# A change to a kernel

A Trainium2 kernel in Tile. Each change is traced through the code before it is run; then its result is given, and at the end why.

## The inputs

From the reference program:

~~~python
D_MODEL = 1024
BATCH = 1
SEQ = 1024
DEPTH = 2
N_MIXERS = 2
EXPAND = 2
D_INNER = EXPAND * D_MODEL
A_CHUNK = 128
A_GROUPS = 8
A_GROUP_DIM = D_INNER // A_GROUPS
B_HEADDIM = 64
B_HEADS = D_INNER // B_HEADDIM
B_GROUPS = 8
B_HEADS_PER_GROUP = B_HEADS // B_GROUPS
B_STATE = 128
B_CONV = 4
B_CHUNK = 128
B_GN = B_GROUPS * B_STATE
B_CONV_DIM = D_INNER + 2 * B_GN
B_IN_DIM = D_INNER + B_CONV_DIM + B_HEADS
N_A_LAYERS = (DEPTH + 1) // N_MIXERS
N_B_LAYERS = DEPTH // N_MIXERS
NORM_EPS = 1e-6
LN_EPS = 1e-5
kernel_name = "hybrid_sgu_ssd_interleaved"
_drawn_inputs = setup_inputs
def setup_inputs(seed: int = 0) -> dict:
    key = jax.random.key(seed)
    ks = jax.random.split(key, 20)
    f32 = jnp.float32
    nA, nB = N_A_LAYERS, N_B_LAYERS
    x = jax.random.normal(ks[0], (BATCH, SEQ, D_MODEL), f32)
    norm_w = 1.0 + 0.02 * jax.random.normal(ks[1], (DEPTH, D_MODEL), f32)
    final_norm_w = 1.0 + 0.02 * jax.random.normal(ks[2], (D_MODEL,), f32)
    a_w_in = jax.random.normal(ks[3], (nA, D_MODEL, 3 * D_INNER), f32) * D_MODEL ** -0.5
    a_ln_w = 1.0 + 0.02 * jax.random.normal(ks[4], (nA, D_INNER), f32)
    a_ln_b = 0.02 * jax.random.normal(ks[5], (nA, D_INNER), f32)
    a_w_s = jax.random.normal(ks[6], (nA, A_GROUPS, A_CHUNK, A_CHUNK), f32) * A_CHUNK ** -0.5
    a_b_s = 1.0 + 0.1 * jax.random.normal(ks[7], (nA, A_GROUPS, A_CHUNK), f32)
    a_w_out = jax.random.normal(ks[8], (nA, D_INNER, D_MODEL), f32) * D_INNER ** -0.5
    b_w_in = jax.random.normal(ks[9], (nB, D_MODEL, B_IN_DIM), f32) * D_MODEL ** -0.5
    b_conv_w = jax.random.normal(ks[10], (nB, B_CONV, B_CONV_DIM), f32) * B_CONV ** -0.5
    b_conv_b = 0.02 * jax.random.normal(ks[11], (nB, B_CONV_DIM), f32)
    dt0 = jnp.exp(jax.random.uniform(ks[12], (nB, B_HEADS), f32, np.log(1e-3), np.log(1e-1)))
    b_dt_bias = dt0 + jnp.log(-jnp.expm1(-dt0))
    b_a_log = jnp.log(jax.random.uniform(ks[13], (nB, B_HEADS), f32, 1.0, 16.0))
    b_d_skip = 1.0 + 0.1 * jax.random.normal(ks[14], (nB, B_HEADS), f32)
    b_norm_w = 1.0 + 0.02 * jax.random.normal(ks[15], (nB, D_INNER), f32)
    b_w_out = jax.random.normal(ks[16], (nB, D_INNER, D_MODEL), f32) * D_INNER ** -0.5
    return {"x": x, "norm_w": norm_w, "final_norm_w": final_norm_w,
            "a_w_in": a_w_in, "a_ln_w": a_ln_w, "a_ln_b": a_ln_b, "a_w_s": a_w_s, "a_b_s": a_b_s,
            "a_w_out": a_w_out,
            "b_w_in": b_w_in, "b_conv_w": b_conv_w, "b_conv_b": b_conv_b, "b_dt_bias": b_dt_bias,
            "b_a_log": b_a_log, "b_d_skip": b_d_skip, "b_norm_w": b_norm_w, "b_w_out": b_w_out}
def setup_inputs(seed=0):
    import zlib
    import numpy as np
    out = dict(_drawn_inputs(seed))
    spreads = {}
    factors = {'final_norm_w': 2.783,
     'a_ln_w': 7.191,
     'a_ln_b': 6.761,
     'b_conv_b': 3.19,
     'b_norm_w': 4.342}
    for name, (base, spread) in spreads.items():
        noise = np.random.default_rng([zlib.crc32(name.encode()), seed]).standard_normal(out[name].shape)
        drawn = base * np.exp(spread * noise) if base else spread * noise
        out[name] = __import__('jax').numpy.asarray(drawn.astype(out[name].dtype))
    for name, factor in factors.items():
        out[name] = (out[name] * factor).astype(out[name].dtype)
    return out
~~~

## The kernel

This version passes the check below. Parts that the changes do not touch are left out, as marked.

~~~python
from contextlib import ExitStack, nullcontext
import concourse.bass as bass
import concourse.tile as tile
from concourse import mybir
from concourse.masks import make_identity
from concourse._compat import with_exitstack
F32 = mybir.dt.float32
F32R = mybir.dt.float32r
AF = mybir.ActivationFunctionType
ALU = mybir.AluOpType
PSUM = bass.MemoryType.PSUM
DRAM = bass.MemoryType.DRAM
P = 128
T = 1024
D = 1024
DI = 2048
NT = T // P
KD = D // P
KI = DI // P
G = 8
NH = 32
NORM_EPS = 1e-6
LN_EPS = 1e-5
# ... lines 24 to 46 left out
):
# ... lines 48 to 52 left out
    cst = ctx.enter_context(tc.tile_pool(name="cst", bufs=1))
    sb = ctx.enter_context(tc.tile_pool(name="sb", bufs=1))
    psum = ExitStack()
    ctx.enter_context(psum)
    ps = [psum.enter_context(tc.tile_pool(name="ps", bufs=1, space=PSUM))]
    dr = ctx.enter_context(tc.tile_pool(name="dr", bufs=1, space=DRAM))
    def s8(shape, name, dt=F32):
        return sb.tile(shape, dt, name=name, tag="s8", bufs=16)
    def q4(shape, name):
        return sb.tile(shape, F32, name=name, tag="q4", bufs=6)
    def k2(shape, name, dt=F32):
        return sb.tile(shape, dt, name=name, tag="k2", bufs=3)
    def k1(shape, name):
        return sb.tile(shape, F32, name=name, tag="k1", bufs=3)
    def tiny(shape, name):
        return sb.tile(shape, F32, name=name, tag="tiny", bufs=8)
    def wr(shape, name="wr"):
        return sb.tile(shape, F32, name=name, tag="wr", bufs=4)
    def wh(shape):
        return sb.tile(shape, F32R, name="wh", tag="wh", bufs=3)
    def wl(shape):
        return sb.tile(shape, F32R, name="wl", tag="wl", bufs=3)
    def acc(name):
        return ps[0].tile([P, 512], F32, name=name, tag="acc", bufs=2 * ACC2)
    def acc2(name):
        return ps[0].tile([P, 2, 512], F32, name=name, tag="acc2", bufs=ACC2)
    def sm(name):
        return ps[0].tile([P, 512], F32, name=name, tag="sm", bufs=8 - 2 * ACC2)
    def new_psum(name):
        psum.close()
        ps[0] = psum.enter_context(tc.tile_pool(name=name, bufs=1, space=PSUM))
    def split(hi, lo, src, eng=None):
        nc.scalar.copy(out=hi, in_=src)
        return (eng or nc.vector).tensor_tensor(out=lo, in0=src, in1=hi.bitcast(F32), op=ALU.subtract)
    def load_w(srcs, kt, name):
        n = sum(s.shape[1] for s in srcs)
        raw = wr([P, kt, n])
        o = 0
        for s in srcs:
            w = s.shape[1]
            nc.sync.dma_start(out=raw[:, :, o:o + w], in_=s.rearrange("(k p) n -> p k n", p=P))
            o += w
        hi, lo = wh([P, kt, n]), wl([P, kt, n])
        split(hi, lo, raw)
        return hi, lo
    def mm3(o, l, r, start, stop, more=False):
        kw = dict(skip_group_check=more)
        nc.tensor.matmul(out=o, lhsT=l[0], rhs=r[0], start=start, stop=False, **kw)
        nc.tensor.matmul(out=o, lhsT=l[0], rhs=r[1], start=False, stop=False, **kw)
        nc.tensor.matmul(out=o, lhsT=l[1], rhs=r[0], start=False, stop=stop, **kw)
    def rsqrt_a(v, n, rows=P):
        r = tiny([P, 8], "rr")[:rows, :n]
        nc.gpsimd.tensor_tensor(r, v, mhalf[:rows, :n], ALU.pow)
        return r
    def rsqrt_b(dst, v, r, n, rows=P):
        u = tiny([P, 8], "ru")[:rows, :n]
        if n == 1:
            nc.vector.scalar_tensor_tensor(u, r, v, r, ALU.mult, ALU.mult)
        else:
            nc.vector.tensor_tensor(u, r, r, ALU.mult)
            nc.vector.tensor_tensor(u, u, v, ALU.mult)
        nc.vector.tensor_scalar(u, u, -0.5, 1.5, ALU.mult, ALU.add)
        nc.vector.tensor_tensor(dst, r, u, ALU.mult)
    def rsqrt(dst, src, scale, eps, n, rows=P):
        v = tiny([P, 8], "rv")[:rows, :n]
        nc.vector.tensor_scalar(v, src, scale, eps, ALU.mult, ALU.add)
        rsqrt_b(dst, v, rsqrt_a(v, n, rows), n, rows)
    ident = cst.tile([P, P], F32, name="ident")
    make_identity(nc, ident)
    ones = cst.tile([P, P], F32, name="ones")
    nc.vector.memset(ones, 1.0)
    mask = cst.tile([P, P], F32, name="mask")
    nc.gpsimd.affine_select(out=mask, in_=ones, pattern=[[1, P]], compare_op=ALU.is_ge,
                            fill=0.0, base=0, channel_multiplier=-1)
    mhalf = cst.tile([P, 8], F32, name="mhalf")
    nc.vector.memset(mhalf, -0.5)
    def new_H(names):
        return {n: (s8([P, 4, 512], "hh", F32R), s8([P, 4, 512], "hl", F32R)) for n in names}
    nwb = [k2([P, 512], "nwb") for _ in range(2)]
    xr = x.rearrange("(c p) d -> c p d", p=P)
    HS = new_H(("A11", "A12", "A22", "S1", "S2", "S3", "S4"))
    class Block:
        def __init__(self, H, W, token_major, done, eng=nc.vector, cols=256):
            self.H, self.W, self.token_major, self.done, self.eng = H, W, token_major, done, eng
            self.cols, self.units = cols, 2 if token_major else cols // P
            self.b, self.Y, self.acc, self.u, self.wide, self.t2 = {}, {}, {}, {}, False, None
        def load(self, kh, j):
            r = wr([P, 4, self.cols])
            nc.sync.dma_start(out=r, in_=self.W(kh, j).rearrange("(k p) n -> p k n", p=P))
            self.b[kh, j] = r
        def sums(self):
            if self.t2 is None:
                b, TT = self.b, self.eng.tensor_tensor
                if self.wide:
                    t12 = s8([P, 2, 4, 256], "t12")
                    self.t1, self.t2 = t12[:, 0], t12[:, 1]
                else:
                    self.t1, self.t2 = q4([P, 4, self.cols], "t1"), q4([P, 4, self.cols], "t2")
                TT(out=self.t1, in0=b[0, 1], in1=b[0, 0], op=ALU.subtract)
                TT(out=self.t2, in0=b[1, 1], in1=self.t1, op=ALU.subtract)
        def prep(self, n, lo=None):
# ... lines 154 to 158 left out
            if n == 7:
                TT(out=b[0, 1], in0=b[1, 1], in1=b[0, 1], op=ALU.subtract)
            src = {1: b[0, 0], 2: b[1, 0], 4: b[1, 0], 7: b[0, 1], 3: b[1, 1]}.get(n)
            if src is None:
                src = self.t1 if n == 5 else self.t2
# ... lines 164 to 166 left out
        def mm(self, n, i, post=True, halves=(0, 1)):
            Xh, Xl = self.H[("A11", "A12", "S4", "A22", "S1", "S2", "S3")[n - 1]]
            Y = self.Y[n]
            on = {6: 1, 7: 1, 3: 5}.get(n, n)
            if n == 4 and 7 in self.acc:
                on = 1
# ... lines 173 to 177 left out
            if self.token_major:
                for j in halves:
                    s = slice((2 * i + j) * P, (2 * i + j + 1) * P)
                    for k in range(4):
                        mm3(o[:, j * 256:(j + 1) * 256], [Xh[:, k, s], Xl[:, k, s]], [y_[:, k, :] for y_ in Y],
                            k == 0 and j == 0 and not more, k == 3, more or j == 1)
            else:
                m = slice(i * P, (i + 1) * P)
                for k in range(4):
                    mm3(o, [y_[:, k, m] for y_ in Y], [Xh[:, k, :], Xl[:, k, :]],
                        k == 0 and not more, k == 3, more)
            if post:
# ... lines 190 to 206 left out
        def run(self, order=(1, 2, 6, 7, 4, 5, 3), between=None):
            if not self.b:
                for kh, j in ((0, 0), (1, 0), (0, 1), (1, 1)):
                    self.load(kh, j)
            for n in order:
                if n not in self.Y:
                    self.prep(n)
                for i in range(self.units):
                    self.mm(n, i)
                if n == 6 and between is not None:
                    between()
    v_d = [dr.tile([P, NT, 256], F32, name=f"v_d{g}") for g in range(G)]
    stats = cst.tile([P, NT, G, 6], F32, name="stats")
# ... lines 220 to 233 left out
        def W(kh, j):
            c = 2 * DI + (2 * gp + j) * 256
            return a_w_in[kh * 512:(kh + 1) * 512, c:c + 256]
        return Block(HS, W, True, done)
    prow, prow2 = k1([P, P], "prow"), k1([P, P], "prow2")
    def head():
        blk = v_block(0)
        V, S, G = nc.vector, nc.scalar, nc.gpsimd
        TTv, TTg = V.tensor_tensor, G.tensor_tensor
        rows, F, TP, ss, rs = {}, {}, {}, {}, {}
        def load_x(t, dst):
            nc.sync.dma_start(out=dst, in_=xr[t])
            rows[t] = dst
            F[t] = dst.rearrange("p (h k t) -> p h k t", h=2, k=4)
        def sq(t):
            if t % 2 == 0:
                ss[t] = tiny([P, 8], "ss")
            junk = HS["S4"][t // 2 % 2][:, t % 2 * 2:t % 2 * 2 + 2].rearrange("p a b -> p (a b)")
            S.activation(junk, rows[t], AF.Square, accum_out=ss[t // 2 * 2][:, t % 2:t % 2 + 1])
        def rs_a(t):
            v = ss[t][:, 0:2]
            V.tensor_scalar(v, v, 1.0 / D, NORM_EPS, ALU.mult, ALU.add)
            ss[t + 1] = rsqrt_a(v, 2)
        def rs_b(t):
            r = tiny([P, 8], "rs")
            rsqrt_b(r[:, 0:2], ss[t][:, 0:2], ss[t + 1], 2)
            rs[t], rs[t + 1] = r[:, 0:1], r[:, 1:2]
        def norm(t):
            for kh in (0, 1) if t < 4 else (1, 0):
                xh = rows[t][:, kh * 512:(kh + 1) * 512]
                V.scalar_tensor_tensor(xh, xh, rs[t], nwb[kh], ALU.mult, ALU.mult)
        def tr(t):
            tp = [(sm if t in (0, 3, 5, 7) else acc)("tp") for _ in range(2)]
            for kh in (0, 1) if t < 4 else (1, 0):
                for k in range(4):
                    nc.tensor.transpose(out=tp[kh][:, k * P:(k + 1) * P],
                                        in_=rows[t][:, (kh * 4 + k) * P:(kh * 4 + k + 1) * P], identity=ident)
            TP[t] = [a.rearrange("p (k t) -> p k t", k=4) for a in tp]
        def part(name, t):
            sl = slice(t % 4 * P, (t % 4 + 1) * P)
            return [m[:, :, sl] for m in HS[name]]
        def hi(name, t, src):
            S.copy(out=part(name, t)[0], in_=src)
        def lo(name, t, src):
            h_, l_ = part(name, t)
            TTv(out=l_, in0=src, in1=h_.bitcast(F32), op=ALU.subtract)
        def copy(t, kh):
            S.copy(out=F[t][:, kh], in_=TP[t][kh])
        def yhi(n, src, eng=S.copy):
            blk.Y[n] = (wh([P, 4, 256]), wl([P, 4, 256]))
            eng(out=blk.Y[n][0], in_=src)
        def ylo(n, src, eng=TTv):
            eng(out=blk.Y[n][1], in0=src, in1=blk.Y[n][0].bitcast(F32), op=ALU.subtract)
        def again(t):
            h_, l_ = part("A12", t)
            TTg(out=F[t][:, 1], in0=h_.bitcast(F32), in1=l_.bitcast(F32), op=ALU.add)
        def s3(t):
            TTg(out=F[t - 4][:, 0], in0=F[t - 4][:, 0], in1=F[t][:, 0], op=ALU.subtract)
        def s1(t, eng):
            eng(out=F[t][:, 0], in0=F[t][:, 0], in1=F[t][:, 1], op=ALU.add)
        def s2(t):
            TTv(out=F[t][:, 1], in0=F[t][:, 1], in1=F[t - 4][:, 0], op=ALU.subtract)
        def s4(t, eng=TTg):
            eng(out=F[t - 4][:, 1], in0=F[t - 4][:, 1], in1=F[t][:, 1], op=ALU.subtract)
# ... lines 298 to 307 left out
        for kh, j in ((0, 0), (1, 0), (0, 1), (1, 1)):
# ... lines 309 to 386 left out
        for kh, j in ((0, 0), (1, 0), (0, 1), (1, 1)):
# ... lines 388 to 410 left out
    par = cst.tile([P, 208], F32, name="par")
# ... lines 412 to 417 left out
    for gp in range(G // 2):
# ... lines 419 to 422 left out
        if gp == 1:
# ... lines 424 to 429 left out
            wcT_d = dr.tile([P, G, P], F32, name="wcT_d")
            addb_d = dr.tile([P, G, 2, P], F32, name="addb_d")
# ... lines 432 to 447 left out
    mv = cst.tile([P, NT, 2], F32, name="mv")
    for t in range(NT):
        nc.vector.bn_aggr(out=mv[:, t, :], in_=stats[:, t])
    vr = cst.tile([P, NT], F32, name="vr")
    rsqrt(vr, mv[:, :, 1], 1.0, LN_EPS, NT)
    y_d = []
    for g in range(G):
        v = s8([P, NT, 256], "v")
        nc.sync.dma_start(out=v, in_=v_d[g])
        mw = sb.tile([P, 3, P], F32, name="mw", tag="mw", bufs=1)
        nc.sync.dma_start(out=mw[:, 0, :], in_=wcT_d[:, g, :])
        nc.sync.dma_start(out=mw[:, 1:3, :], in_=addb_d[:, g])
        def normalize():
            for t in range(NT):
                nc.vector.tensor_scalar(v[:, t, :], v[:, t, :], mv[:, t, 0:1], vr[:, t:t + 1],
                                        ALU.subtract, ALU.mult)
        y = s8([P, 2, T], "y")
        def done_zu(name, i, a, b):
            th, j = int(name[1]) - 1, int(name[2]) - 1
            ym = y[:, i, th * 512:(th + 1) * 512]
            TT = nc.vector.tensor_tensor
            if j == 0:
                if b is not None:
                    TT(out=ym, in0=a, in1=b, op=ALU.add)
                    a = ym
                nc.scalar.activation(ym, a, AF.Silu)
            else:
                TT(out=b, in0=a, in1=b, op=ALU.add)
                TT(out=ym, in0=b, in1=ym, op=ALU.mult)
        Block(HS, lambda kh, j: a_w_in[kh * 512:(kh + 1) * 512, j * DI + g * 256:j * DI + (g + 1) * 256],
              False, done_zu).run(between=normalize)
        for m in range(2):
            c = g * 2 + m
            for th in range(2):
                mx = sm("mx")
                for q in range(4):
                    nc.tensor.matmul(out=mx[:, q * P:(q + 1) * P], lhsT=v[:, th * 4 + q, m * P:(m + 1) * P],
                                     rhs=mw[:, 0, :], start=True, stop=True)
                tmp = k2([P, 4, P], "mxs")
                nc.vector.scalar_tensor_tensor(
                    tmp, mx.rearrange("p (a b) -> p a b", a=4), lnw(c),
                    mw[:, 1 + m, :].unsqueeze(1).broadcast_to([P, 4, P]), ALU.mult, ALU.add)
                yv = y[:, m, th * 512:(th + 1) * 512].rearrange("p (a b) -> p a b", a=4)
                nc.vector.tensor_tensor(out=yv, in0=tmp, in1=yv, op=ALU.mult)
        yd = dr.tile([P, 2, T], F32, name=f"y_d{g}")
        y_d.append(yd)
        nc.gpsimd.dma_start(out=yd, in_=y)
    class Out:
        ORDER = (1, 7, 2, 6, 4, 5, 3)
        def __init__(self, src, w, scale, res, accs, keep, ran, pool=()):
            self.src, self.w, self.scale, self.res, self.accs, self.keep = src, w, scale, res, accs, keep
            self.ran, self.had, self.late = ran, set(), []
            self.A, self.B, self.ops, self.acc, self.u, self.ss, self.guess = {}, {}, {}, {}, {}, {}, {}
            self.Y3, self.pool = [], pool
        def half(self, th, nb):
            return self.u[{(0, 0): "u1", (0, 1): "u2", (1, 0): "c21", (1, 1): "u3"}[th, nb]]
        def row(self, th, tt, nb):
            return self.half(th, nb)[tt]
        def load_a(self, i, kh, c):
            if c % 2 == 0:
                self.A[i, kh, c // 2] = s8([P, 4, 512], "ya")
            raw = self.a(i, kh, c)
            g = 4 * kh + c
            src = self.src[g][:, :, i * 512:(i + 1) * 512]
            if self.scale is None:
                nc.sync.dma_start(out=raw, in_=src)
            else:
                self.scale(raw, src, g, i)
        def load_b(self, kh, nb, q):
            t = self.B[kh, nb, q] = s8([P, 4, 512], "wb")
            r = kh * 1024 + q * 512
            nc.sync.dma_start(out=t, in_=self.w[r:r + 512, nb * 512:(nb + 1) * 512].rearrange("(k p) n -> p k n", p=P))
        def a(self, i, kh, c):
            return self.A[i, kh, c // 2][:, 2 * (c % 2):2 * (c % 2) + 2, :]
        def b(self, kh, nb, c):
            return self.B[kh, nb, c // 2][:, 2 * (c % 2):2 * (c % 2) + 2, :]
        def prep(self, n, c):
            if (n, c) in self.ops:
                return
            self.fetch(n, c)
            A, B = self.a, self.b
            (i, j), (k, l) = {1: ((0, 0), (0, 0)), 7: ((0, 0), (0, 1)), 2: ((0, 1), (1, 0)),
                              6: ((0, 0), (0, 0)), 4: ((1, 1), (1, 0)), 5: ((1, 0), (0, 0))}[n]
            x, y = A(i, j, c), B(k, l, c)
            xh, xl = (sb.tile([P, 2, 512], F32R, name=m, tag="wr", bufs=4) for m in ("xh", "xl"))
            yh, yl = wh([P, 2, 512]), wl([P, 2, 512])
            split(xh, xl, x)
            split(yh, yl, y, nc.gpsimd if n in self.pool else None)
            self.ops[n, c] = (xh, xl), (yh, yl)
            TT = nc.gpsimd.tensor_tensor
            if n == 1:
                TT(out=x, in0=x, in1=A(1, 0, c), op=ALU.subtract)
                TT(out=B(0, 1, c), in0=B(1, 1, c), in1=B(0, 1, c), op=ALU.subtract)
            elif n == 7:
                TT(out=B(0, 0, c), in0=y, in1=B(0, 0, c), op=ALU.add)
        def sums(self, n, c):
            A, B, TT = self.a, self.b, nc.gpsimd.tensor_tensor
            if n == 2:
                TT(out=A(0, 0, c), in0=A(1, 1, c), in1=A(0, 0, c), op=ALU.subtract)
            elif n == 6:
                TT(out=B(1, 0, c), in0=B(1, 0, c), in1=B(0, 0, c), op=ALU.subtract)
                TT(out=A(0, 1, c), in0=A(0, 1, c), in1=A(0, 0, c), op=ALU.subtract)
            elif n == 4:
                TT(out=B(0, 0, c), in0=B(1, 1, c), in1=B(0, 0, c), op=ALU.subtract)
                TT(out=A(1, 0, c), in0=A(1, 0, c), in1=A(1, 1, c), op=ALU.add)
        def fetch(self, n, c):
            need = {1: (("a", 0, 0), ("b", 0, 0), ("a", 1, 0), ("b", 0, 1), ("b", 1, 1)),
                    2: (("a", 0, 1), ("b", 1, 0)), 22: (("a", 1, 1),), 4: (("b", 1, 1),)}.get(n, ())
            for kind, i, k in need:
                if kind == "a":
                    if (i, k, c) not in self.had:
                        self.load_a(i, k, c)
                        self.had.add((i, k, c))
                elif c % 2 == 0 and ((i, k, c // 2) not in self.B or (n == 4 and not self.keep)):
                    self.load_b(i, k, c // 2)
        def product(self, n, hook=None):
            if n in (1, 2, 5):
                self.acc[n] = self.accs(n)
            if n == 4:
                t = s8([P, 4, 512], "u")
                self.u["c21"] = [t[:, k, :] for k in range(4)]
                for i in range(4):
                    nc.sync.dma_start(out=t[:, i, :], in_=self.res(4 + i, 0))
            o = self.acc[n] = self.acc[{7: 1, 6: 1, 4: 1, 3: 5}.get(n, n)]
            more = n not in (1, 2, 5)
            seq = [(m, c) for m in self.ORDER[:6] for c in range(4)]
            for c in range(4):
                self.prep(n, c)
                at = seq.index((n, c)) + 1
                if at < len(seq) and seq[at][0] in self.ran:
                    self.prep(*seq[at])
                self.flush()
                if hook is not None:
                    hook(n, c)
                X, Y = self.ops.pop((n, c))
                for i in range(4):
                    for k in range(2):
                        mm3(o[i], [m[:, k, i * P:(i + 1) * P] for m in X], [m[:, k, :] for m in Y],
                            not more and c == 0 and k == 0, c == 3 and k == 1, more)
                    if c == 3 and i:
                        self.post(n, i - 1)
                    if c == 3 and i == 3:
                        self.post(n, i)
                    if n == 2 and i == 0:
                        self.add_res(0, c, 0, nc.gpsimd)
                    if n == 4 and i == 3:
                        self.add_res(0, c, 1, nc.vector)
                        self.add_res(1, c, 1, nc.vector)
                    yield
        def prep_last(self, c):
            if c % 2 == 0:
                self.Y3.append((s8([P, 4, 512], "yh", F32R), s8([P, 4, 512], "yl", F32R)))
            s_ = slice(2 * (c % 2), 2 * (c % 2) + 2)
            split(self.Y3[-1][0][:, s_], self.Y3[-1][1][:, s_], self.b(1, 1, c))
        def prep_unit(self, i, eng=None):
            h_, l_ = wh([P, 8, P]), wl([P, 8, P])
            for q in range(2):
                s_ = slice(4 * q, 4 * q + 4)
                split(h_[:, s_], l_[:, s_], self.A[0, 1, q][:, :, i * P:(i + 1) * P], eng)
            self.ops[3, i] = h_, l_
        def last_mm(self, i):
            o = self.acc[3] = self.acc[5]
            Yh, Yl = zip(*self.Y3)
            if (3, i) not in self.ops:
                self.prep_unit(i)
            X = self.ops.pop((3, i))
            for k in range(8):
                mm3(o[i], [m[:, k, :] for m in X], [m[k // 4][:, k % 4, :] for m in (Yh, Yl)],
                    False, k == 7, True)
        def post(self, n, i):
            u, a = self.u, self.acc[n][i]
            if i == 0 and n in (1, 7):
                t = s8([P, 4, 512], "u")
                u["u1" if n == 1 else "u2"] = [t[:, k, :] for k in range(4)]
            if i % 2 == 0 and n == 6:
                t = q4([P, 2, 512], "u")
                u.setdefault("u3", []).extend([t[:, 0, :], t[:, 1, :]])
            if n == 1:
                nc.scalar.copy(out=u["u1"][i], in_=a)
            elif n == 7:
                nc.vector.tensor_tensor(out=u["u2"][i], in0=u["u1"][i], in1=a, op=ALU.subtract)
            elif n == 6:
                nc.scalar.copy(out=u["u3"][i], in_=a)
                self.soon(n, i, lambda: nc.vector.tensor_tensor(out=u["u2"][i], in0=u["u3"][i], in1=u["u2"][i],
                                                                op=ALU.add))
            if n in (2, 4, 5, 3):
                th, nb = {2: (0, 0), 4: (1, 0), 5: (1, 1), 3: (0, 1)}[n]
                r = self.row(th, i, nb)
                self.soon(n, i, lambda: nc.vector.tensor_tensor(out=r, in0=a, in1=r, op=ALU.add))
                self.soon(n, i + 1, lambda: self.square(th, i, nb))
        def flush(self):
            while self.late:
                self.late.pop(0)()
        def soon(self, n, i, f):
            if i < 3 or n in (5, 3):
                f()
            else:
                self.late.append(f)
        def add_res(self, th, i, nb, eng):
            t = k2([P, 512], "res")
            nc.sync.dma_start(out=t, in_=self.res(th * 4 + i, nb))
            r = self.row(th, i, nb)
            eng.tensor_tensor(out=r, in0=r, in1=t, op=ALU.add)
        def square(self, th, tt, nb):
            if (th, tt) not in self.ss:
                self.ss[th, tt] = stats[:, th * 4 + tt, int(self.keep), :]
            ss = self.ss[th, tt]
            junk = sb.tile([P, 512], mybir.dt.bfloat16, name="junk", tag="k1", bufs=3)
            nc.scalar.activation(junk, self.row(th, tt, nb), AF.Square, accum_out=ss[:, nb:nb + 1])
            if nb == 0:
                nc.vector.tensor_scalar(ss[:, 0:1], ss[:, 0:1], 1.0 / D, NORM_EPS, ALU.mult, ALU.add)
        def rstd_half(self, th):
            v = stats[:, th * 4:th * 4 + 4, int(self.keep), :]
            nc.vector.scalar_tensor_tensor(v[:, :, 2], v[:, :, 1], 1.0 / D, v[:, :, 0], ALU.mult, ALU.add)
            r = tiny([P, 8], "rh")[:, 0:4]
            rsqrt_b(r, v[:, :, 2], rsqrt_a(v[:, :, 2], 4), 4)
            return r
        def rstd_a(self, th, tt):
            ss = self.ss[th, tt]
            nc.vector.scalar_tensor_tensor(ss[:, 2:3], ss[:, 1:2], 1.0 / D, ss[:, 0:1], ALU.mult, ALU.add)
            self.guess[th, tt] = rsqrt_a(ss[:, 2:3], 1)
        def rstd_b(self, th, tt):
            ss = self.ss.pop((th, tt))
            rsqrt_b(ss[:, 3:4], ss[:, 2:3], self.guess.pop((th, tt)), 1)
            return ss[:, 3:4]
    h1_d = [dr.tile([P, D], F32, name=f"h1_d{t}") for t in range(NT)]
# ... lines 674 to 679 left out
    f01_d = dr.tile([P, 4, 512], F32, name="f01_d")
    def store_h1(th, tt, nb):
        nc.scalar.dma_start(out=h1_d[th * 4 + tt][:, nb * 512:(nb + 1) * 512], in_=ao.row(th, tt, nb))
    def hook_a(n, c):
        if n == 7:
            ao.fetch(2, c), ao.fetch(22, c)
        elif n in (2, 6, 4):
            ao.sums(n, c)
    for n in (1, 7, 2, 6, 4):
        for _ in ao.product(n, hook_a):
# ... lines 690 to 694 left out
    hv = cst.tile([P, 4], F32, name="hv")
# ... lines 696 to 698 left out
    dsk = cst.tile([P, 16], F32, name="dsk")
# ... lines 700 to 706 left out
    dtr = cst.tile([P, 256], F32, name="dtr")
    z_d = [dr.tile([P, 2, T], F32, name=f"z_d{g}") for g in range(G)]
    def z_block(b, eng=nc.vector):
        wide = 256 if b < 3 else 128
        def done(name, i, a, u):
            th, j = 2 - int(name[1]), int(name[2]) - 1
            zt = k2([P, 512], "zt")
            if u is not None:
                nc.vector.tensor_tensor(out=zt, in0=a, in1=u, op=ALU.add)
                a = zt
            nc.scalar.activation(zt, a, AF.Silu)
            g, m = (2 * b + j, i) if b < 3 else (6, j)
            nc.gpsimd.dma_start(out=z_d[g][:, m, th * 512:(th + 1) * 512], in_=zt)
        def W(kh, j):
            c = 512 * b + j * wide
            return b_w_in[kh * 512:(kh + 1) * 512, c:c + wide]
        return Block(H2, W, False, done, eng, wide)
    def dt_load():
        raw = wr([P, 8, 32])
        nc.sync.dma_start(out=raw, in_=b_w_in[:, c0:c0 + 32].rearrange("(k p) n -> p k n", p=P))
        hi, lo = (sb.tile([P, 8, 32], F32R, name="wdt", tag="k1", bufs=3) for _ in range(2))
        split(hi, lo, raw)
        return hi, lo
    def dt_mm(th, w):
        pd = sm("pd")
        for k in range(8):
            mm3(pd[0:32, :], [m[:, k, :] for m in w],
                [m[:, k % 4, :] for m in H2[f"A{2 - th}{k // 4 + 1}"]], k == 0, k == 7)
        for j in range(2):
            q = th * 2 + j
            nc.scalar.activation(dtr[q * 32:(q + 1) * 32, :], pd[0:32, j * 256:(j + 1) * 256], AF.Identity,
                                 bias=hv[0:32, 0:1])
# ... lines 739 to 744 left out
        def norm(th, tt, rs):
            row = nrm[th, tt] = q4([P, D], "nrm")
            for nb in (0, 1) if th else (1, 0):
                cl = slice(nb * 512, (nb + 1) * 512)
                V.scalar_tensor_tensor(row[:, cl], ao.row(th, tt, nb), rs, nwb[:, cl], ALU.mult, ALU.mult)
        def tr(th, tt):
            tp = [acc("tp") for _ in range(2)]
            for kh in (0, 1) if th else (1, 0):
                for k in range(4):
                    nc.tensor.transpose(out=tp[kh][:, k * P:(k + 1) * P],
                                        in_=nrm[th, tt][:, (kh * 4 + k) * P:(kh * 4 + k + 1) * P], identity=ident)
            TP[th, tt] = [a.rearrange("p (k t) -> p k t", k=4) for a in tp]
        def part(name, tt):
            return [m[:, :, tt * P:(tt + 1) * P] for m in H2[name]]
        def hi(name, tt, src):
            S.copy(out=part(name, tt)[0], in_=src)
        def lo(name, tt, src):
            h_, l_ = part(name, tt)
            TTv(out=l_, in0=src, in1=h_.bitcast(F32), op=ALU.subtract)
        def first(tt):
            if tt == 0:
                H2.update(new_H(("A11", "A12")))
            if tt % 2 == 0:
                st["f"] = s8([P, 2, 2, 4, P], "f")
            F[1, tt] = st["f"][:, tt % 2]
            for kh in range(2):
                hi(("A11", "A12")[kh], tt, TP[1, tt][kh])
                S.copy(out=F[1, tt][:, kh], in_=TP[1, tt][kh])
                lo(("A11", "A12")[kh], tt, TP[1, tt][kh])
        def second(tt):
            if tt == 0:
                H2.update(new_H(("A22", "S1", "S2", "S3", "S4")))
            f = F[0, tt] = nrm[0, tt].rearrange("p (h k t) -> p h k t", h=2, k=4)
            hi("A22", tt, TP[0, tt][1])
            for kh in (1, 0):
                S.copy(out=f[:, kh], in_=TP[0, tt][kh])
            lo("A22", tt, TP[0, tt][1])
            nc.scalar.dma_start(out=f01_d[:, :, tt * P:(tt + 1) * P], in_=f[:, 0])
        def s31(tt):
            S3[tt] = k2([P, 4, P], "s3")
            TTg(out=S3[tt], in0=F[1, tt][:, 0], in1=F[0, tt][:, 0], op=ALU.subtract)
            TTg(out=F[0, tt][:, 1], in0=F[0, tt][:, 0], in1=F[0, tt][:, 1], op=ALU.add)
        def s2(tt):
            f0 = F[1, tt][:, 0]
            TTv(out=f0, in0=F[0, tt][:, 1], in1=f0, op=ALU.subtract)
            hi("S2", tt, f0)
            lo("S2", tt, f0)
        def s4(tt):
            f1 = F[1, tt][:, 1]
            TTg(out=f1, in0=f1, in1=F[1, tt][:, 0], op=ALU.subtract)
        def both(name, tt, src):
            hi(name, tt, src)
            lo(name, tt, src)
        def rs(tt):
            return ao.rstd_b(0, tt)
        for n, _ in enumerate(ao.product(5)):
# ... lines 801 to 804 left out
        for kh, j in ((0, 0), (1, 0), (0, 1), (1, 1)):
# ... lines 806 to 879 left out
        for kh, j in ((0, 0), (1, 0), (0, 1), (1, 1)):
# ... lines 881 to 895 left out
        return wdt
    for c in range(4):
        ao.prep_last(c)
    zb[0].eng, zb[0].wide = nc.gpsimd, True
    with tc.manual_schedule():
        wdt = into_b()
    zb[1].run((2, 6, 7, 4, 5, 3))
    for b in range(2, 4):
        zb[b].run()
    raw = s8([P, 4, 512], "f01")
    nc.sync.dma_start(out=raw, in_=f01_d)
    H2.update(new_H(("A21",)))
    split(*H2["A21"], raw)
    dt_mm(0, wdt)
    new_psum("ps_b")
    dtw = s8([P, 6, 256], "dtw")
    e_, s_, s2, p_ = (dtw[:, i, :] for i in range(4))
    V = nc.vector
    V.scalar_tensor_tensor(e_, dtr, -1.0, dtr, ALU.mult, ALU.min)
    nc.scalar.activation(e_, e_, AF.Exp)
    V.tensor_scalar(s_, e_, 2.0, None, ALU.add)
    V.reciprocal(s_, s_)
    V.tensor_tensor(s_, s_, e_, ALU.mult)
    V.tensor_tensor(s2, s_, s_, ALU.mult)
    V.tensor_scalar(p_, s2, 1.0 / 17, None, ALU.mult)
    for k in range(7, 0, -1):
        V.scalar_tensor_tensor(p_, p_, 1.0 / (2 * k + 1), s2, ALU.add, ALU.mult)
    V.scalar_tensor_tensor(p_, p_, 1.0, s_, ALU.add, ALU.mult)
    V.tensor_scalar(s2, dtr, 0.0, None, ALU.max)
    dt = dtr
    V.scalar_tensor_tensor(dt, p_, 2.0, s2, ALU.mult, ALU.add)
    cs = dtw[:, 4, :]
    dA = dtw[:, 0, :]
    V.tensor_scalar(dA, dt, nA, None, ALU.mult)
    for j in range(2):
        V.tensor_tensor_scan(cs[:, j * P:(j + 1) * P], ones, dA[:, j * P:(j + 1) * P], 0.0, ALU.mult, ALU.add)
    ecs = dtw[:, 1, :]
    nc.scalar.activation(ecs, cs, AF.Exp)
    dte = dtw[:, 2, :]
    for j in range(2):
        V.tensor_scalar(dte[:, j * P:(j + 1) * P], cs[:, j * P:(j + 1) * P], cs[:, j * P + P - 1:j * P + P], -1.0,
                        ALU.subtract, ALU.mult)
    nc.scalar.activation(dte, dte, AF.Exp)
    cs_d = dr.tile([8, NH, P], F32, name="cs_d")
    ecs_d = dr.tile([8, NH, P], F32, name="ecs_d")
    dec_d = dr.tile([8, NH], F32, name="dec_d")
    for q in range(4):
        rs_ = slice(q * 32, (q + 1) * 32)
        for sc, src in ((cs_d, cs), (ecs_d, ecs)):
            nc.sync.dma_start(out=sc[2 * q:2 * q + 2].rearrange("c h l -> h c l"),
                              in_=src[rs_, :].rearrange("h (c l) -> h c l", c=2))
        for j in range(2):
            nc.sync.dma_start(out=dec_d[2 * q + j].rearrange("(h o) -> h o", o=1),
                              in_=ecs[rs_, j * P + P - 1:j * P + P])
    tk = s8([P, 2048], "tk")
    tok = tk[:, 0:768].rearrange("p (v c r) -> p v c r", v=3, c=2)
    decb = tk[:, 768:1024]
    for i, src in enumerate((dt, dte, cs)):
        tp = sm("tp")
        for j in range(2):
            nc.tensor.transpose(out=tp[:, j * P:(j + 1) * P], in_=src[:, j * P:(j + 1) * P], identity=ident)
        nc.scalar.copy(out=tok[:, i], in_=tp[:, 0:256].rearrange("p (c r) -> p c r", c=2))
    nc.sync.dma_start(out=decb, in_=dec_d.rearrange("c h -> (c h)").partition_broadcast(P))
    def tokc(v, c, g):
        q, j = c // 2, c % 2
        return tok[:, v, j, q * 32 + 4 * g:q * 32 + 4 * g + 4]
    def proj_steps(g, st):
        X = s8([P, 2, T], "X")
        BC = s8([P, 2, T], "BC")
        st.update(X=X, BC=BC)
        for kind, cols in (("x", (DI + g * 256, DI + g * 256 + 128)),
                           ("bc", (2 * DI + g * P, 2 * DI + 1024 + g * P))):
            def srcs(kh):
                r = slice(kh * 512, (kh + 1) * 512)
                if kind == "bc":
                    return [b_w_in[r, c:c + P] for c in cols]
                return [b_w_in[r, cols[0]:cols[0] + 256]]
            W = [load_w(srcs(kh), 4, "wb") for kh in range(2)]
            ab = [acc2("ab") for _ in range(2)]
            for kh in range(2):
                for m in range(2):
                    for th in range(2):
                        for k in range(4):
                            l = [w[:, k, m * P:(m + 1) * P] for w in W[kh]]
                            r = [h_[:, k, :] for h_ in H2[f"A{2 - th}{kh + 1}"]]
                            mm3(ab[m][:, th, :], l, r, kh == 0 and k == 0, kh == 1 and k == 3)
                        yield
            for m in range(2):
                a = ab[m].rearrange("p a b -> p (a b)")
                dst = (X if kind == "x" else BC)[:, m, :]
                ch = (cols[m] - DI) // P
                nc.scalar.activation(dst, a, AF.Identity, scale=convw(3, ch), bias=convb(ch))
                for s in range(1, 4):
                    V.scalar_tensor_tensor(dst[:, s:], a[:, :T - s], convw(3 - s, ch), dst[:, s:],
                                           ALU.mult, ALU.add)
        for t_ in (X, BC):
            nc.scalar.activation(t_, t_, AF.Silu)
    def z_last(Z):
        c = (G - 1) * 256
        W = [load_w([b_w_in[kh * 512:(kh + 1) * 512, c:c + 256]], 4, "wb") for kh in range(2)]
        for m in range(2):
            az = acc2("az")
            for kh in range(2):
                for th in range(2):
                    for k in range(4):
                        mm3(az[:, th, :], [w[:, k, m * P:(m + 1) * P] for w in W[kh]],
                            [h_[:, k, :] for h_ in H2[f"A{2 - th}{kh + 1}"]], kh == 0 and k == 0, kh == 1 and k == 3)
                    yield
            nc.scalar.activation(Z[:, m, :], az.rearrange("p a b -> p (a b)"), AF.Silu)
    gd, last_mul = [], [None]
    ss_d = dr.tile([G, T], F32, name="ss_d")
    rs_d = dr.tile([G, T], F32, name="rs_d")
    def ssd_steps(g, st):
        X, BC = st["X"], st["BC"]
        if g < G - 1:
            Z = s8([P, 2, T], "Z")
            nc.sync.dma_start(out=Z, in_=z_d[g])
        else:
            Z = st["Z"]
        E = s8([P, 2, 8, P], "E")
        for f in range(2):
            for pt in range(2):
                nc.sync.dma_start(out=E[f * 64:(f + 1) * 64, pt],
                                  in_=ecs_d[:, 4 * g + 2 * pt + f, :].partition_broadcast(64))
        work = {}
        state = [None]
        def stage_a(c):
            cl = slice(c * P, (c + 1) * P)
            w = q4([P, 1024], "cw")
            xdt = w[:, 0:256].rearrange("p (h d) -> p h d", h=4)
            xdw = w[:, 256:512].rearrange("p (h d) -> p h d", h=4)
            btok, cbm = w[:, 512:640], w[:, 640:768]
            if c % 2 == 0:
                csb = q4([P, 2, 4, P], "csb")
                nc.sync.dma_start(
                    out=csb.rearrange("p c h l -> p c (h l)"),
                    in_=cs_d[c:c + 2, 4 * g:4 * g + 4, :].rearrange("c h l -> c (h l)").partition_broadcast(P))
                work["csb"] = csb
            csb = work["csb"]
            tp = sm("tp")
            for i, src in enumerate((X[:, 0, cl], X[:, 1, cl], BC[:, 0, cl])):
                nc.tensor.transpose(out=tp[:, i * P:(i + 1) * P], in_=src, identity=ident)
            nc.tensor.matmul(out=tp[:, 384:512], lhsT=BC[:, 0, cl], rhs=BC[:, 1, cl], start=True, stop=True)
            V.tensor_tensor(out=xdt, in0=tp[:, 0:256].rearrange("p (h d) -> p h d", h=4),
                            in1=tokc(0, c, g).unsqueeze(2).broadcast_to([P, 4, 64]), op=ALU.mult)
            if c < 7:
                nc.gpsimd.tensor_tensor(out=xdw, in0=xdt,
                                        in1=tokc(1, c, g).unsqueeze(2).broadcast_to([P, 4, 64]), op=ALU.mult)
                nc.scalar.copy(out=btok, in_=tp[:, 256:384])
            V.tensor_tensor(out=cbm, in0=tp[:, 384:512], in1=mask, op=ALU.mult)
            wl = k2([P, 4, P], "wls")
            for j in range(4):
                nc.scalar.activation(wl[:, j, :], csb[:, c % 2, j, :], AF.Relu, scale=-1.0,
                                     bias=tokc(2, c, g)[:, j:j + 1])
            nc.scalar.activation(wl, wl, AF.Exp, scale=-1.0)
            V.tensor_tensor(out=wl, in0=wl, in1=cbm.unsqueeze(1).broadcast_to([P, 4, P]), op=ALU.mult)
            work[c] = (w, xdt, xdw, btok, wl)
        def stage_b(c):
            cl = slice(c * P, (c + 1) * P)
            w, xdt, xdw, btok, wl = work.pop(c)
            yy = sm("yy")
            for j in range(4):
                pt, f = j // 2, j % 2
                nc.tensor.matmul(out=yy[f * 64:(f + 1) * 64, pt * P:(pt + 1) * P], lhsT=xdt[:, j, :],
                                 rhs=wl[:, j, :], start=True, stop=True)
            if c > 0:
                for pt in range(2):
                    nc.tensor.matmul(out=yy[:, 256 + pt * P:384 + pt * P],
                                     lhsT=state[0][:, pt * P:(pt + 1) * P], rhs=BC[:, 1, cl],
                                     start=True, stop=True)
            if c < 7:
                sp = sm("sp")
                nc.tensor.matmul(out=sp[:, 0:256], lhsT=btok, rhs=xdw, start=True, stop=True)
                s_new = k1([P, 256], "state")
                if c == 0:
                    V.tensor_copy(out=s_new, in_=sp[:, 0:256])
                else:
                    db = decb[:, c * NH + 4 * g:c * NH + 4 * g + 4].unsqueeze(2).broadcast_to([P, 4, 64])
                    V.tensor_tensor(out=s_new.rearrange("p (h d) -> p h d", h=4),
                                    in0=state[0].rearrange("p (h d) -> p h d", h=4), in1=db, op=ALU.mult)
                    V.tensor_tensor(out=s_new, in0=sp[:, 0:256], in1=s_new, op=ALU.add)
                state[0] = s_new
            t2 = w[:, 768:1024].rearrange("p (m l) -> p m l", m=2)
            for pt in range(2):
                V.scalar_tensor_tensor(t2[:, pt, :], X[:, pt, cl], dsk[:, 2 * g + pt:2 * g + pt + 1],
                                       yy[:, pt * P:(pt + 1) * P], ALU.mult, ALU.add)
            if c > 0:
                t1 = k1([P, 2, P], "t1")
                V.tensor_tensor(out=t1, in0=yy[:, 256:512].rearrange("p (m l) -> p m l", m=2),
                                in1=E[:, :, c, :], op=ALU.mult)
                V.tensor_tensor(out=t2, in0=t2, in1=t1, op=ALU.add)
            last_mul[0] = V.tensor_tensor(out=Z[:, :, cl], in0=Z[:, :, cl], in1=t2, op=ALU.mult)
            return last_mul[0]
        stage_a(0)
        yield
        for c in range(8):
            if c < 7:
                stage_a(c + 1)
                yield
            last = stage_b(c)
            c0 = 5 if g < G - 1 else 0
            if g > 0 and c == c0:
                tail = group_rstd(g - 1, 0, T, last)
            if g > 0 and c == c0 + 1:
                tail(last)
            if g == G - 1 and c % 4 == 3:
                square_sums(Z, c // 4)
            if g == G - 1 and c == 3:
                half = group_rstd(g, 0, 512, last)
            if g == G - 1 and c == 4:
                half(last)
            yield
        if g == G - 1:
            gd.append(Z)
            return
        g_d = dr.tile([P, 2, T], F32, name=f"g_d{g}")
        gd.append(g_d)
        nc.gpsimd.dma_start(out=g_d, in_=Z)
        sq = [q4([P, T], "gsq") for _ in range(2)]
        for m in range(2):
            nc.scalar.activation(sq[m], Z[:, m, :], AF.Square)
        V.tensor_tensor(out=sq[0], in0=sq[0], in1=sq[1], op=ALU.add)
        sr = q4([1, T], "srow")
        for th in range(2):
            pr = sm("pr")
            nc.tensor.matmul(out=pr[0:1, :], lhsT=ones[:, 0:1], rhs=sq[0][:, th * 512:(th + 1) * 512],
                             start=True, stop=True)
            nc.scalar.copy(out=sr[:, th * 512:(th + 1) * 512], in_=pr[0:1, :])
        nc.gpsimd.dma_start(out=ss_d[g:g + 1, :], in_=sr)
        yield
    def square_sums(Z, th):
        sl = slice(th * 512, (th + 1) * 512)
        sq = q4([P, 2, 512], "gsq")
        nc.scalar.activation(sq, Z[:, :, sl], AF.Square)
        pr = sm("pr")
        for m in range(2):
            nc.tensor.matmul(out=pr[0:1, :], lhsT=ones[:, 0:1], rhs=sq[:, m, :], start=m == 0, stop=m == 1)
        sr = k2([1, 512], "srow")
        nc.scalar.copy(out=sr, in_=pr[0:1, :])
        nc.gpsimd.dma_start(out=ss_d[G - 1:G, sl], in_=sr)
    def group_rstd(g, t0, n, after):
        c = n // P
        sv = tiny([P, 8], "sv")
        nc.sync.dma_start(out=sv[:, 0:c], in_=ss_d[g, t0:t0 + n].rearrange("(p c) -> p c", c=c))
        behind = lambda i: nullcontext() if i is None else tc.issue_after(i.ins)
        with behind(after):
            nc.vector.tensor_scalar(sv[:, 0:c], sv[:, 0:c], 1.0 / 256, NORM_EPS, ALU.mult, ALU.add)
            r = rsqrt_a(sv[:, 0:c], c)
        def tail(after, queue=nc.gpsimd):
            rv = tiny([P, 8], "rvv")[:, 0:c]
            with behind(after):
                rsqrt_b(rv, sv[:, 0:c], r, c)
            queue.dma_start(out=rs_d[g, t0:t0 + n].rearrange("(p c) -> p c", c=c), in_=rv)
        return tail
    def interleave(a, na, b, nb):
        ia = 0
        for i in range(nb):
            next(b, None)
            while ia * nb < (i + 1) * na:
                next(a, None)
                ia += 1
        for _ in b:
            pass
        for _ in a:
            pass
    prev = None
    for g in range(G):
        st = {}
        pj = proj_steps(g, st)
        if prev is None:
            for _ in pj:
                pass
        else:
            interleave(ssd_steps(g - 1, prev), 18, pj, 16)
        prev = st
    rbs = {}
    def weights(g, th):
        if (g, th) not in rbs:
            n = min(2 - g % 2, G - 1 - g) or 1
            t = q4([P, 2, 512], "rb")
            nc.sync.dma_start(out=t[:, 0:n], in_=rs_d[g:g + n, th * 512:(th + 1) * 512].partition_broadcast(P))
            for k in range(n):
                rbs[g + k, th] = t[:, k]
        return rbs[g, th]
    def gscale(raw, src, g, th):
        rb = weights(g, th)
        if g < G - 1:
            nc.sync.dma_start(out=raw, in_=src)
            src = raw
        for m in range(2):
            V.scalar_tensor_tensor(raw[:, m, :], src[:, m, :], bnw(2 * g + m), rb, ALU.mult, ALU.mult)
    outr = out.rearrange("(c p) d -> c p d", p=P)
    def accs_b(n):
        if n == 1:
            return [t[:, i, :] for t in [acc2("bo") for _ in range(2)] for i in range(2)]
        if n == 2:
            t = acc2("bo")
            return [t[:, 0, :], t[:, 1, :], sm("bo"), sm("bo")]
        return [sm("bo"), sm("bo"), acc2("bo")[:, 0, :], acc2("bo")[:, 0, :]]
    bo = Out(gd, b_w_out, gscale, lambda t, nb: h1_d[t][:, nb * 512:(nb + 1) * 512], accs_b, False, (1, 7, 2),
             (7,))
    def finish_b(th, tt, rs):
        l, r = bo.row(th, tt, 0), bo.row(th, tt, 1)
        nc.scalar.activation(l, l, AF.Identity, scale=rs)
        nc.sync.dma_start(out=outr[th * 4 + tt][:, 0:512], in_=l)
        nc.vector.scalar_tensor_tensor(r, r, rs, fnwb[:, 512:], ALU.mult, ALU.mult)
        nc.sync.dma_start(out=outr[th * 4 + tt][:, 512:], in_=r)
    def weigh_left(th):
        for tt in range(4):
            r = bo.row(th, tt, 0)
            last = nc.vector.tensor_tensor(out=r, in0=r, in1=fnwb[:, 0:512], op=ALU.mult)
        return last
    def bo_first():
        yield from bo.product(1)
        for n, _ in enumerate(bo.product(7)):
            if n in (4, 8):
                bo.fetch(2, n // 4 - 1)
            yield
    prev["Z"] = s8([P, 2, T], "Z")
    zl = z_last(prev["Z"])
    last_ssd = ssd_steps(G - 1, prev)
    for _ in range(6):
        next(zl)
    next(last_ssd)
    for _ in zl:
        pass
    interleave(last_ssd, 17, bo_first(), 32)
    def into_end():
        def hook(n, c):
            if (n, c) == (2, 0):
                bo.fetch(2, 2)
                half = group_rstd(G - 1, 512, 512, None)
                bo.fetch(22, 0)
                half(None, nc.scalar)
            elif (n, c) == (2, 1):
                bo.fetch(2, 3), bo.fetch(22, 1)
                bo.sums(2, 0)
            elif (n, c) == (2, 2):
                bo.fetch(22, 2), bo.fetch(22, 3)
                bo.sums(2, 1)
            elif (n, c) == (2, 3):
                bo.sums(2, 2)
            elif n in (6, 4):
                if (n, c) == (6, 0):
                    bo.sums(2, 3)
                if n == 6 and c % 2:
                    bo.fetch(4, c - 1)
                bo.sums(n, c)
                if (n, c) == (6, 2):
                    weigh_left(0)
            elif n == 5:
                bo.prep_last(c)
                if c == 1:
                    weigh_left(1)
                if c == 3:
                    bo.prep_unit(0)
        bo.ran = Out.ORDER
        for n in (2, 6, 4, 5):
            for _ in bo.product(n, hook):
                pass
        bo.prep_unit(1)
        r1 = bo.rstd_half(1)
        for tt in range(4):
            bo.last_mm(tt)
            if 0 < tt < 3:
                bo.prep_unit(tt + 1)
            if tt:
                bo.post(3, tt - 1)
                bo.rstd_a(0, tt - 1)
            finish_b(1, tt, r1[:, tt:tt + 1])
            if tt:
                finish_b(0, tt - 1, bo.rstd_b(0, tt - 1))
        bo.post(3, 3)
        bo.rstd_a(0, 3)
        finish_b(0, 3, bo.rstd_b(0, 3))
    fnwb = q4([P, D], "fnwb")
    nc.sync.dma_start(out=fnwb, in_=final_norm_w.partition_broadcast(P))
    with tc.manual_schedule():
        into_end()
_INS = ['x', 'norm_w', 'final_norm_w', 'a_w_in', 'a_ln_w', 'a_ln_b', 'a_w_s', 'a_b_s', 'a_w_out', 'b_w_in',
        'b_conv_w', 'b_conv_b', 'b_dt_bias', 'b_a_log', 'b_d_skip', 'b_norm_w', 'b_w_out']
_OUTS = [((1, 1024, 1024), 'float32')]
def kernel(**inputs):
    import numpy as _np
    import concourse.bacc as _bacc
    import concourse.tile as _tile
    from concourse import mybir as _mybir
    from concourse.bass_utils import run_bass_kernel_spmd as _run
    nc = _bacc.Bacc("TRN2", target_bir_lowering=False, num_devices=1)
    arrays, args = {}, []
    for name in _INS:
        a = _np.ascontiguousarray(inputs[name])
        arrays[f"in_{name}_dram"] = a
        args.append(nc.dram_tensor(f"in_{name}_dram", a.shape, _mybir.dt.from_np(a.dtype), kind="ExternalInput").ap())
    for i, (shape, dtype) in enumerate(_OUTS):
        dt = _mybir.dt.from_np(_np.dtype(dtype))
        args.append(nc.dram_tensor(f"out_{i}_dram", shape, dt, kind="ExternalOutput").ap())
    with _tile.TileContext(nc) as tc:
        kernel_body(tc, *args)
    r = _run(nc, [arrays], core_ids=[0])
    got = tuple(r.results[0][f"out_{i}_dram"] for i in range(len(_OUTS)))
    return got[0]
~~~

## The check

Each version is built for the chip and then run in the instruction-level simulator with its race detector on. The run must end, and the outputs must be finite and agree with the reference within bounds. A version can fail by a data race, a semaphore race, a deadlock, NaN or inf, wrong values, a read of memory that it has not written, or a refusal by the build. The simulator fills memory that was never written with NaN and refuses most reads of bytes that still belong to an earlier tile. Tile gives a tile its slot at its first write; tiles of one tag take their slots in the order in which the code first writes them, while other ready work may be reordered; a deadlock over slots is found when the kernel is built.

## Change 1, to the kernel above

~~~diff
--- before.py
+++ after.py
@@ -552,7 +552,8 @@
                 TT(out=A(1, 0, c), in0=A(1, 0, c), in1=A(1, 1, c), op=ALU.add)
         def fetch(self, n, c):
             need = {1: (("a", 0, 0), ("b", 0, 0), ("a", 1, 0), ("b", 0, 1), ("b", 1, 1)),
-                    2: (("a", 0, 1), ("b", 1, 0)), 22: (("a", 1, 1),), 4: (("b", 1, 1),)}.get(n, ())
+                    2: (("a", 0, 1), ("b", 1, 0)), 22: (("a", 1, 1),),
+                    11: (("a", 0, 0), ("b", 0, 0), ("a", 1, 0)), 4: (("b", 1, 1),)}.get(n, ())
             for kind, i, k in need:
                 if kind == "a":
                     if (i, k, c) not in self.had:
@@ -993,15 +994,16 @@
     def z_last(Z):
         c = (G - 1) * 256
         W = [load_w([b_w_in[kh * 512:(kh + 1) * 512, c:c + 256]], 4, "wb") for kh in range(2)]
-        for m in range(2):
+        for th in range(2):
             az = acc2("az")
             for kh in range(2):
-                for th in range(2):
+                for m in range(2):
                     for k in range(4):
-                        mm3(az[:, th, :], [w[:, k, m * P:(m + 1) * P] for w in W[kh]],
+                        mm3(az[:, m, :], [w[:, k, m * P:(m + 1) * P] for w in W[kh]],
                             [h_[:, k, :] for h_ in H2[f"A{2 - th}{kh + 1}"]], kh == 0 and k == 0, kh == 1 and k == 3)
+                    if (kh, m) == (1, 1):
+                        nc.scalar.activation(Z[:, :, th * 512:(th + 1) * 512], az, AF.Silu)
                     yield
-            nc.scalar.activation(Z[:, m, :], az.rearrange("p a b -> p (a b)"), AF.Silu)
     gd, last_mul = [], [None]
     ss_d = dr.tile([G, T], F32, name="ss_d")
     rs_d = dr.tile([G, T], F32, name="rs_d")
@@ -1193,7 +1195,7 @@
             return [t[:, 0, :], t[:, 1, :], sm("bo"), sm("bo")]
         return [sm("bo"), sm("bo"), acc2("bo")[:, 0, :], acc2("bo")[:, 0, :]]
     bo = Out(gd, b_w_out, gscale, lambda t, nb: h1_d[t][:, nb * 512:(nb + 1) * 512], accs_b, False, (1, 7, 2),
-             (7,))
+             ())
     def finish_b(th, tt, rs):
         l, r = bo.row(th, tt, 0), bo.row(th, tt, 1)
         nc.scalar.activation(l, l, AF.Identity, scale=rs)
@@ -1211,15 +1213,20 @@
             if n in (4, 8):
                 bo.fetch(2, n // 4 - 1)
             yield
+    NZ = 3
     prev["Z"] = s8([P, 2, T], "Z")
     zl = z_last(prev["Z"])
     last_ssd = ssd_steps(G - 1, prev)
-    for _ in range(6):
+    for _ in range(NZ):
         next(zl)
-    next(last_ssd)
+    for c in range(2):
+        bo.fetch(11, c)
+    for _ in range(8 - NZ):
+        next(last_ssd)
+        next(zl)
     for _ in zl:
         pass
-    interleave(last_ssd, 17, bo_first(), 32)
+    interleave(last_ssd, 9 + NZ, bo_first(), 32)
     def into_end():
         def hook(n, c):
             if (n, c) == (2, 0):
~~~

### Trace

1. The diff by hunk:
   - `fetch` gets key `11`: three operands of product 1 (`A[0,0]`, `B[0,0]`, `A[1,0]`), tag `s8`, with `rb` tiles in `q4`.
   - `z_last` swaps its loops. `az` (tag `acc2`, two banks) now holds the two m's of one th, and Silu writes `Z[:, :, th half]` before the last yield of that th.
   - `pool` becomes `()`, so the low split of y for product 7 moves from GpSimd to Vector.
   - The driver advances `zl` 3 times, runs `fetch(11, 0)` and `fetch(11, 1)`, then alternates `last_ssd` and `zl` 5 times, drains `zl`, and interleaves with na = 12 in place of 17.

2. PSUM groups in `z_last`. For th=0 the order is (kh,m) = (0,0),(0,1),(1,0),(1,1). `start` is true at `kh == 0 and k == 0`, once for each m, and `az[:, m, :]` is 512 fp32, exactly one bank. Does the start for m=1 clear m=0's written bits while that sum is open? The Trainium skill page on PSUM limits the clear to the one 2 KiB bank that holds the output, and m=0 sits in the other bank. The second half of each sum (kh=1) has start false and adds. Both sums are closed at (1,1), before the activation.

3. Operands of the Silu. The output `Z[:, :, th*512:(th+1)*512]` is [128,2,512] and `az` is [128,2,512], fp32, from PSUM to SBUF on ScalarE: legal. The moving operand `H2[f"A{2 - th}{kh + 1}"]` and the slice `m * P` match the old pairing, so Z[m, th] gets the same 24 matmuls in the same order.

4. Does `stage_b` read Z before anything wrote it? `zl` has 8 yields; the Silu for th=0 is issued in its 4th next, that for th=1 in its 8th. Three nexts come first. Loop trip 1: ssd next 1 is `stage_a(0)`, then zl 4 issues Silu th=0. Trip 2: `stage_a(1)`, zl 5. Trip 3: `stage_b(0)` reads columns 0:128, already written. Trip 4: `stage_a(2)`. Trip 5: `stage_b(1)` reads columns 128:256, then zl 8 issues Silu th=1. `stage_b(4)`, the first reader of columns 512 and up, comes later in the interleave. Every read has its producer earlier in the code, and the tile dependencies supply the waits.

5. First writes of `s8`, 16 slots. Is there a slot for each before H2 is released? Live when `fetch(11, 0)` runs: A11, A12, A22 as hi and lo = 6 (A21 is read last in `zl`'s second next), `tk` = 1, X and BC of group 7 = 2, total 9. Group 6's X, BC, Z, E end with instructions already issued, among them `dma_start(out=g_d, in_=Z)` and the squares. `fetch(11, 0)` adds `A[0,0,0]`, `B[0,0,0]`, `A[1,0,0]`: 12. `fetch(11, 1)` adds none, since both loads open a tile only at even c. Then E is 13. Z's `tile()` call is earlier, but its first write is now after E's, and after A22's last reads: 12. This leaves four slots free, with no further first write before `zl` ends and the last slots of A11 and A12 return.

6. Could a hidden `s8` tile spoil that sum? A tile living through the ssd would also count in the later peak, traced next, which was 15 in the passing order. The steady loop needs 8 + 1 + 4 + 1 = 14, since the new BC is first written after the last uses of the old X, BC, Z and E, so two tiles could hide there. No printed line holds another tile.

7. The later peak. During product 1: tk, X, BC, E, Z = 5, plus A00, A10, B00, B01 with two tiles each = 8, plus `u1` at trip 13 = 14. With `keep` False, B11 is dead after product 1's GpSimd subtractions, so it is not in the 14. At trip 20 `fetch(2, 0)` adds `A[0,1,0]` and `B[1,0,0]`: 15, since `B[0,1,0]` was read last in `prep(7, 1)`. `fetch(2, 1)` adds none.

8. `u2` needs another slot at `post(7, 0)`, c=3 and i=1 of product 7, trip 29. Has the ssd issued its last use of X, BC and E by then? After trip 28 the loop `ia * 32 < 29 * 12` = 348 stops at ia = 11 (10·32 = 320 is below, 352 is not). With the 5 earlier nexts that makes 16. The generator's yields are 1 + 7·2 + 1 = 16, so next 16 has issued `stage_b(7)` and `square_sums(Z, 1)`. X, BC and E can be released ahead of `u2`. Next 17 only runs `gd.append(Z)`. Total nexts 5 + 12 = 17 agree with the old 1 + 16 + a finishing call.

9. New early reads in `fetch(11, ...)`. `load_a` indexes `self.src[g]` at g = 0 and 1; `gd` holds entries 0 to 6 since `ssd_steps(6)` has finished. `gscale` calls `weights(0, th)`, which reads `rs_d[0:2]`; row 0 was written in `ssd_steps(1)`, row 1 in `ssd_steps(2)`. `g_d0` and `g_d1` were stored by their own generators. Group 7 is first asked for in `into_end`'s `bo.fetch(2, 3)`, after the append.

10. Does the later `fetch(1, c)` load twice or lose data? `had` holds (0,0,0), (0,0,1), (1,0,0), (1,0,1), and `(0, 0, 0)` is in `self.B`, so only B01 and B11 load for c=0. At c=2 nothing is in `had`, and all five load. `prep(1, c)` alters A00 only after its split, as before.

11. Tag `q4`, 6 slots. The prefetch opens two `rb` tiles, each read by c=0 and c=1 at once, both done before E. In the interleave `rb` for groups 2 and 3 opens at trip 4 (prep of (1,2)) and is read last at trip 8. Meanwhile at most two `cw` and one current `csb` live: 5. `gsq` after `stage_b(3)` finds one `cw`, one `csb` and at most two `rb`, making 5. No cycle.

12. Tags `wr`, `wh`, `wl`: `z_last` loads both W pairs at its first next, holding 2 of 3 in `wh` and `wl`. `stage_a` and `stage_b` open none of these (the local `wl` is tag `k2`), nor does `fetch`. `bo.prep` starts only after `zl` is drained.

13. Queues. PE now mixes ssd matmuls (tag `sm`) into `z_last` (tag `acc2`). `stage_b(0)` on Vector waits for Silu th=0, which waits for PE work ahead of it. The second `az` waits at most for an earlier `acc2` tile. The `issue_after` edges in `group_rstd(6, ...)` point at an already issued `stage_b(0)` or `stage_b(1)` multiply. All waits point backward.

14. `pool = ()`: `split(yh, yl, y, None)` takes `nc.vector` for an SBUF fp32 subtract into float32r, the same form product 1 uses. The GpSimd in-place add for n=7, `out=B(0, 0, c), in0=y`, does not write y.

15. Weighing. No fault found. The riskiest access is the first write of Z after the three prefetched tiles and E, filling `s8` to 12 of 16; `fetch(11, 1)` opens no tile and `zl` is drained before `bo_first`. The second tight place is `u2`, closed by ia = 11 at trip 29. The forecast is that the version passes, with slight doubt over left-out holders of `s8`.

Verdict before the run: it passes the check (chance of passing: 88 in 100).

### Result

The version passed the check.

## Why change 1 passed

A near version read memory that it had not written, or went out of bounds:

~~~text
RuntimeError: Attempt to read data for sbuf tensor Z_11000 (id: 1163) accessed memory that's potentially conflicting with
  - Z_10477 (line 60, id: 1114)
~~~

From that version to this one:

~~~diff
--- before.py
+++ after.py
@@ -995,13 +995,14 @@
         c = (G - 1) * 256
         W = [load_w([b_w_in[kh * 512:(kh + 1) * 512, c:c + 256]], 4, "wb") for kh in range(2)]
-        for m in range(2):
+        for th in range(2):
             az = acc2("az")
             for kh in range(2):
-                for th in range(2):
+                for m in range(2):
                     for k in range(4):
-                        mm3(az[:, th, :], [w[:, k, m * P:(m + 1) * P] for w in W[kh]],
+                        mm3(az[:, m, :], [w[:, k, m * P:(m + 1) * P] for w in W[kh]],
                             [h_[:, k, :] for h_ in H2[f"A{2 - th}{kh + 1}"]], kh == 0 and k == 0, kh == 1 and k == 3)
+                    if (kh, m) == (1, 1):
+                        nc.scalar.activation(Z[:, :, th * 512:(th + 1) * 512], az, AF.Silu)
                     yield
-            nc.scalar.activation(Z[:, m, :], az.rearrange("p a b -> p (a b)"), AF.Silu)
     gd, last_mul = [], [None]
     ss_d = dr.tile([G, T], F32, name="ss_d")
@@ -1213,5 +1214,5 @@
                 bo.fetch(2, n // 4 - 1)
             yield
-    NZ = 4
+    NZ = 3
     prev["Z"] = s8([P, 2, T], "Z")
     zl = z_last(prev["Z"])
~~~

`stage_b(0)` runs `V.tensor_tensor(out=Z[:, :, cl], in0=Z[:, :, cl], in1=t2, op=ALU.mult)` on both m while `z_last` is still being advanced. It is the third `next(last_ssd)`. Three nexts of `zl` come before the loop and one in each trip. The fourth, in trip 1, issues `nc.scalar.activation(Z[:, :, th * 512:(th + 1) * 512], az, AF.Silu)` for th=0. Columns 0:512 of both m are therefore written before `stage_b(0)` and `stage_b(1)` read 0:256. The eighth, in trip 5, writes the rest, ahead of `stage_b(4)`, which is ssd next 11.

The near version had m outermost, with the Silu of `Z[:, m, :]` after that m's four yields. With `NZ = 4`, the fifth next wrote m=0 in trip 1. The ninth, in the drain, would write m=1. `stage_b(0)` in trip 3 read m=1 first. The message names exactly this state: a read of `Z_11000` over bytes still belonging to `Z_10477`. That the reader is `stage_b(0)` is likely, since the message gives no instruction. Code order gives the rule: the producer must be issued before the reader.

The original kernel had the same m-outer loop, but one `next(last_ssd)` ran only `stage_a(0)` before `for _ in zl` drained it.

On a chip. No chip run of this version is shown, and a pass in the simulator leaves that open.

The trace in hindsight. The forecast was right. Step 4 decided it. The trip numbers of steps 7, 8, 11 and 15 are values of `i` in `interleave`, counted from zero, while step 4 counts the driver's trips from one; read so, they are right: `u1` at 13, `fetch(2, 0)` at 20, `post(7, 0)` at 29, `rb` from 4 to 8, and a bound of 29·12 = 348 at i = 28, which gives ia = 11. Step 8 is false in "Total nexts 5 + 12 = 17 agree with the old 1 + 16 + a finishing call": the old driver allowed 1 + 17 = 18, one more than the 17 that 16 yields and the finish need, so 17 is still enough. Steps 8 and 15 also make `u2` tighter than it is: both B01 tiles are last read in `prep(7, 1)` and `prep(7, 3)`, issued before `post(7, 0)`, so `u2` need not wait for X, BC or E. The pass settles the doubt over hidden `s8` holders as far as this build goes.

To carry over. When a consumer generator is interleaved with the one that fills its tile, count nexts to each producing write and check that it covers every slice the consumer reads, on all axes, before that read is issued.
